# A change to a kernel

A Trainium2 kernel in raw Bass. Each change is traced through the code before it is run; then its result is given, and at the end why.

## The inputs

From the reference program:

~~~python
D_MODEL = 1024
BATCH = 1
SEQ = 512
DEPTH = 1
GRID_W = 64
CTX_LEN = 256
N_HEADS = 8
N_KV_HEADS = 2
HEAD_DIM = 64
GQA_GROUP = N_HEADS // N_KV_HEADS
ATT_WIDTH = N_HEADS * HEAD_DIM
KV_WIDTH = N_KV_HEADS * HEAD_DIM
CONV_WIDTH = D_MODEL - ATT_WIDTH
CONV_GROUPS = 8
CONV_K = 3
WINDOW = 128
BLOCK = 128
ROPE_THETA = 10000.0
N_EXPERTS = 16
EC_CAPACITY_FACTOR = 2
D_EXPERT = 1024
EPS = 1e-6
IN_WIDTH = ATT_WIDTH + 2 * KV_WIDTH + 3 * CONV_WIDTH
SPLIT_POINTS = [ATT_WIDTH, ATT_WIDTH + KV_WIDTH, ATT_WIDTH + 2 * KV_WIDTH,
                ATT_WIDTH + 2 * KV_WIDTH + CONV_WIDTH, ATT_WIDTH + 2 * KV_WIDTH + 2 * CONV_WIDTH]
DEPTH_2 = 2
N_MIXERS = 2
N_POOL_LAYERS = (DEPTH_2 + 1) // 2
N_MLA_LAYERS = DEPTH_2 // 2
POOL_WINDOWS = (2, 4, 8, 16)
N_POOL_GROUPS = len(POOL_WINDOWS)
POOL_GROUP = D_MODEL // N_POOL_GROUPS
N_HEADS_2 = D_MODEL // 128
QK_NOPE = 128
QK_ROPE = 64
QK_HEAD = QK_NOPE + QK_ROPE
V_HEAD = 128
Q_LORA = 3 * D_MODEL // 4
Q_BLOCK = 128
def setup_inputs(seed=0):
    out = dict(first_inputs(seed))
    for name, value in second_inputs(seed + 1).items():
        if name != "x":
            out[name + "_2"] = value
    return out
def setup_inputs(seed=0):
    import zlib
    import numpy as np
    out = dict(_drawn_inputs(seed))
    spreads = {}
    factors = {'ctx': 3.254,
     'b_ada': 4.1,
     'sink': 8.0,
     'g_ffn': 2.806,
     'mla_q_norm_2': 8.0,
     'mla_kv_norm_2': 7.184,
     'mla_q_head_norm_2': 8.0,
     'mla_k_head_norm_2': 8.0}
    for name, (base, spread) in spreads.items():
        noise = np.random.default_rng([zlib.crc32(name.encode()), seed]).standard_normal(out[name].shape)
        drawn = base * np.exp(spread * noise) if base else spread * noise
        out[name] = __import__('jax').numpy.asarray(drawn.astype(out[name].dtype))
    for name, factor in factors.items():
        out[name] = (out[name] * factor).astype(out[name].dtype)
    return out
~~~

## The kernel

This version passes the check below. Parts that the changes do not touch are left out, as marked.

~~~python
from contextlib import ExitStack
import numpy as np
import concourse.bass as bass
from concourse import mybir
F32 = mybir.dt.float32
F32R = mybir.dt.float32r
I32 = mybir.dt.int32
ALU = mybir.AluOpType
ACT = mybir.ActivationFunctionType
AX_X = mybir.AxisListType.X
P = 128
T = 512
C = 256
D = 1024
KD = D // P
H, HD = 8, 64
NB = T // P
# ... lines 18 to 29 left out
_names = [("c", KD), ("cctx", KD), ("b_ada", 48), ("g_mix", KD), ("g_ffn", KD), ("conv_w", 12), ("sink", H),
          ("ffn1a", KD), ("ffn2a", KD), ("ffn1b", KD), ("ffn2b", KD), ("mixa", KD), ("mixb", KD),
          ("pool_scale", KD), ("q_norm", KQ), ("kv_norm", KKV), ("qh_nope", 1), ("qh_rope", 1),
          ("kh_nope", 1), ("kh_rope", 1), ("g_final", KD)]
COL, NCOLS = {}, 0
for _n, _k in _names:
    COL[_n] = (NCOLS, _k)
    NCOLS += _k
_tables = [("ident", P), ("turn", P), ("lower", H), ("one_row", 15), ("two_rows", 14), ("slot", SLOTS), ("inv_freq", 1), ("rcount", 15)]
TAB, NTAB = {}, 0
for _n, _k in _tables:
    TAB[_n] = (NTAB, _k)
# ... lines 42 to 62 stand in the diff
        t[:, TAB[name][0]:TAB[name][0] + TAB[name][1]] = v
    put("ident", np.eye(P))
    turn = np.zeros((P, P), np.float32)
    for g in range(0, P, 64):
        for d in range(32):
# ... lines 68 to 70 left out
    put("lower", np.repeat((np.arange(P) < 64)[:, None], H, 1))
    one, two = np.zeros((P, 15), np.float32), np.zeros((P, 14), np.float32)
# ... lines 73 to 76 left out
    put("slot", np.arange(1, SLOTS + 1))
    inv = (np.float32(1) / np.power(np.float32(10000), np.arange(0, 64, 2, dtype=np.float32) / np.float32(64))).astype(np.float32)
    bits = inv.view(np.int32).copy()
    bits[[5, 27]] -= 2
    put("inv_freq", np.tile(bits.view(np.float32), 4)[:, None])
    put("rcount", 1.0 / np.arange(1, 16, dtype=np.float32))
    i, j = np.arange(P)[:, None], np.arange(P)[None, :]
    zero = np.zeros((P, P), np.float32)
    ahead, behind = np.where(j >= i, 0, MASKED), np.where(j <= i, 0, MASKED)
    window = np.concatenate([zero, zero, ahead, zero, behind, zero, zero, zero, behind], 1).astype(np.float32)
    causal = np.concatenate([zero, zero, zero, np.where(j <= i, 0, MASKED)], 1).astype(np.float32)
    inv16 = (np.float32(10000.0) ** (-np.arange(16, dtype=np.float32) / np.float32(16))).astype(np.float32)
    tok = np.arange(T)
    ang = np.concatenate([(tok // 64).astype(np.float32)[:, None] * inv16, (tok % 64).astype(np.float32)[:, None] * inv16], -1)
    rope = np.concatenate([np.tile(np.cos(ang).T, (4, 1)), np.tile(np.sin(ang).T, (4, 1))], 1).astype(np.float32)
    select = np.zeros((MH, MH + MH // 2, P), np.float32)
# ... lines 93 to 96 left out
def build(nc, A, out):
    st = ExitStack()
    with st:
        def sem(name):
            return st.enter_context(nc.semaphore(name))
        base = 16512
        def place(name, shape, dt, at):
            return nc.alloc_sbuf_tensor_at(name, shape, dt, offset=base + at)
        def up(n):
            return (n + 31) // 32 * 32
        KB = 1024
        TILE = T * 4
        X0, HH, HL, G = 0, 16 * KB, 32 * KB, 48 * KB
# ... lines 110 to 113 left out
        CO = TM + 11 * TILE
        x = place("x", [P, KD, T], F32, X0)
        hH = place("hH", [P, KD, T], F32R, HH)
# ... lines 117 to 128 left out
        tabs = place("tabs", [P, NTAB], F32, CO + up(NCOLS * 4))
# ... lines 130 to 134 left out
        stat = place("stat", [P, 64], F32, c2 + 544 + 256 + 96)
# ... lines 136 to 158 left out
        catH, catL = hH, hL
        ring = place("ring", [P, 2 * RING, 1024], F32, G + 24 * KB)
        xt = place("xt", [P, NB, D], F32, G)
# ... lines 162 to 164 left out
        xs = place("xs", [P, D], F32, G + 16 * KB)
# ... lines 166 to 172 left out
        yH = place("yH", [P, D], F32R, G + 16 * KB)
        yL = place("yL", [P, D], F32R, TM)
# ... lines 175 to 183 left out
        top = place("top", [E, 8, 8], F32, TM + 4 * TILE + 512)
        wr = place("wr", [P, KD, E], F32, c2 + 1408)
        wr_gain = place("wr_gain", [P, KD, E], F32, c2 + 1920)
        wr_shift = place("wr_shift", [P, KD, E], F32, c2 + 2432)
        shift_row = place("shift_row", [P, E], F32, c2 + 2944)
# ... lines 189 to 198 stand in the diff
        nL = place("nL", [P, KD, T], F32R, G + 34 * KB)
        oH, oL = nH, nL
        qn = place("qn", [P, MH, T], F32, G + 50 * KB)
        qr = place("qr", [P, 4, T], F32, G + 66 * KB)
        pT2 = [place("pT2a", [P, NB, T], F32, G + 74 * KB), place("pT2b", [P, NB, T], F32, TM)]
# ... lines 204 to 212 left out
        V2 = place("V2", [P, NB, D], F32, HL)
# ... lines 214 to 220 left out
        pb = [pair[i // 2][:, 512 * (i % 2):512 * (i % 2) + 512] for i in range(8)]
        def col(name, k=0):
            return cols[:, COL[name][0] + k:COL[name][0] + k + 1]
        def tab(name, n=None):
            a, k = TAB[name]
            return tabs[:, a:a + (n or k)]
# ... lines 227 to 238 left out
        strip_hi, strip_lo, strip_used = sem("strip_hi"), sem("strip_lo"), sem("strip_used")
        out_taken = sem("out_taken")
        sq_done, ssq_done, norm_summed = sem("sq_done"), sem("ssq_done"), sem("norm_summed")
        std_done, rstd_done = sem("std_done"), sem("rstd_done")
        x_normed, rstd_both = sem("x_normed"), sem("rstd_both")
        h_raw, h_hi, h_lo = sem("h_raw"), sem("h_hi"), sem("h_lo")
# ... lines 245 to 260 left out
        spare_landed = [sem(f"spare_landed{i}") for i in range(SPARE)]
        pick_ready, pickg_ready, pg_turned, pgT_ready = sem("pick_ready"), sem("pickg_ready"), sem("pg_turned"), sem("pgT_ready")
        gathered, xs_act, xs_dve, xs_turned = sem("gathered"), sem("xs_act"), sem("xs_dve"), sem("xs_turned")
        xsT_act, xsT_dve, sil_done, hid_done = sem("xsT_act"), sem("xsT_dve"), sem("sil_done"), sem("hid_done")
        hid_turned, hidT_act, hidT_dve = sem("hid_turned"), sem("hidT_act"), sem("hidT_dve")
# ... lines 266 to 273 stand in the diff
        k_made, keyed, v_made, valued = sem("k_made"), sem("keyed"), sem("v_made"), sem("valued")
        qsum_copied, qsum_turned, qstat_step, qstat_std, scale_ready = sem("qsum_copied"), sem("qsum_turned"), sem("qstat_step"), sem("qstat_std"), sem("scale_ready")
        out_stored = sem("out_stored")
        W_IN, W_OUT, FFN1A = 0, 18, 26
        NFFN = 2 * KF + 2 * KD
        POOL = FFN1A + NFFN
        FFN2A = POOL + 4
# ... lines 281 to 298 left out
        T_MQ = T_MIN + 9
        T_MOUT = T_MQ + 12
        T_FFN2B = T_MOUT + KD
        NX, NCTX, NH2, NFIN, N1A, NMA, N2A, N1B, NMB, NKL, NQL, N2B = range(12)
        KT = [KD] * 9 + [KKV, KQ, KD]
        WID = [T, C] + [T] * 10
# ... lines 305 to 337 left out
        def count(it, before, per, n):
            return before * per + n if it is None else it * per + (before * per + n)
        def shifted(n, it, by=4):
# ... lines 341 to 343 left out
        POOL_BANKS = ((1, 3, 4, 5), (0, 2, 6, 7))
        POOL_STRIP = (2, 3, 1, 0)
        SEQ = [2, 3, 4, 0, 1] + list(range(5, 18))
        K_AT, V_AT, Q_AT = 3, 4, {0: 0, 1: 1, 2: 2, 5: 3}
        ROT_AT = {2: 0, 3: 1, 4: 2, 5: 3, 6: 4}
        ROT_Q = [0, 1, 2, None, 3]
# ... lines 350 to 375 left out
        def _(sp):
            sp.dma_start(cols[:, :], A["cols"]).then_inc(cols_loaded, 16)
            def ada(a):
# ... lines 379 to 385 left out
                sp.dma_start(ada_tile(a), A["w_ada"][k * P:k * P + P, b * 1024:b * 1024 + 1024]).then_inc(ada_ready(a)[0], 16)
            def strip(n, src, it=None):
                if n >= STAGE:
                    sp.wait_ge(strip_lo, shifted(n - STAGE + 1, it))
                sp.dma_start(stage[:, n % STAGE, 0:width[n]], src).then_inc(strip_landed[n % STAGE], 16)
# ... lines 391 to 403 left out
            for a in range(16):
# ... lines 405 to 409 left out
                if a == 11:
                    sp.dma_start(tabs[:, :], A["tabs"][:, 0:NTAB]).then_inc(tabs_loaded, 16)
            strip(W_IN, A["w_in"][SEQ[0]])
            strip(W_IN + 1, A["w_in"][SEQ[1]])
            sp.dma_start(ctx[:, :, :], A["ctx"].rearrange("p (k t) -> p k t", k=KD)).then_inc(ctx_loaded, 16)
# ... lines 415 to 418 left out
            sp.dma_start(rope[:, :, :], A["rope"].rearrange("p (k t) -> p k t", k=2)).then_inc(rope_loaded, 16)
            sp.dma_start(wr[:, :, :], A["w_router"].rearrange("p (k e) -> p k e", k=KD)).then_inc(wr_loaded, 16)
            sp.wait_ge(mod_summed, 2)
            sp.dma_start(window[:, :], A["window"][:, 0:C + 3 * P]).then_inc(window_loaded, 16)
            sp.dma_start(window_first[:, :], A["window"][:, C + 3 * P:2 * C + 5 * P]).then_inc(window_loaded, 16)
# ... lines 424 to 428 left out
            def gate_tile(j):
                if j >= 2:
                    sp.wait_ge(ada_added, 24 + j - 1)
                sp.dma_start(gate_w[:, j % 2, :], A["w_ada"][j * P:j * P + P, 5 * 1024:6 * 1024]).then_inc(gate_landed[j % 2], 16)
# ... lines 433 to 445 left out
            def experts(d, it, slot):
                w = 2 * slot
                sp.dma_start(ring[:, w:w + 2, :], A["experts"][it, d].rearrange("p (e f) -> p e f", e=2)).then_inc(exp_landed[slot], 16)
            def spare_tile(i):
                sp.dma_start(spare[i][:, :, :], A["experts"][0, RING + i].rearrange("p (e f) -> p e f", e=2)).then_inc(spare_landed[i], 16)
# ... lines 451 to 458 left out
            sp.wait_ge(strip_used, FFN1A)
# ... lines 460 to 479 left out
                experts(d, PAIRS - 1, slot_of(d))
            sp.wait_ge(exp_used, LAST + 16)
            ffn_tiles(FFN1A, 0, None)
            ffn(FFN1A, 0, start=1)
# ... lines 484 to 490 stand in the diff
                strip(M_IN + n, A["mla_in"][LAT_ORDER[n]])
                if n == 4:
                    sp.wait_ge(strip_used, M_IN)
                    sp.dma_start(posi[:, :], A["positions"]).then_inc(pos_loaded, 16)
                    sp.dma_start(select[:, :, :], A["select"].rearrange("h (k p) -> h k p", p=P)).then_inc(select_loaded, 16)
            for n in range(2):
                strip(M_K + n, A["kv_up"][n])
            for n in range(12):
                strip(M_Q + n, A["q_up"][Q_ORDER[n]])
            for n in range(2):
                strip(M_V + n, A["kv_up"][2 + n])
            sp.wait_ge(h_lo, LO0[N2B])
            sp.dma_start(cmask[:, :], A["causal"]).then_inc(mask_loaded, 16)
            for n in range(8):
                strip(M_OUT + n, A["mla_out"][n])
# ... lines 506 to 509 left out
            sp.wait_ge(out_stored, 16 * KD)
        @block.gpsimd
        def _(pool):
            pool.memset(ones[:, :], 1.0).then_inc(ones_set, 1)
            pool.memset(eps[:, :], EPS).then_inc(ones_set, 1)
# ... lines 515 to 522 stand in the diff
        @block.scalar
        def _(act):
            def hi(n, it=None):
                if n >= N_STRIPS:
                    return
                landed = 16 * (n // STAGE + 1)
                act.wait_ge(strip_landed[n % STAGE], shifted(landed, it, 16))
                if FFN1A <= n < FFN1A + 2:
                    act.wait_ge(exp_used, LAST + 18)
                elif FFN1A + 2 <= n < FFN1A + 4 and it is None:
                    act.wait_ge(strip_used, FFN1A)
                elif n >= 2:
                    act.wait_ge(strip_used, shifted(n - 1, it))
                act.activation(halves(n)[0], stage[:, n % STAGE, 0:width[n]], ACT.Copy).then_inc(strip_hi, 1)
            def square(q, k, src):
                if SS0[q] + k >= 2:
                    act.wait_ge(ssq_done, SS0[q] + (k if k >= 2 else 0))
                act.activation(sq[:, (SQ0[q] + k) % 2, 0:WID[q]], src, ACT.Square).then_inc(sq_done, 1)
            def root(q, features, at=6):
# ... lines 542 to 545 left out
                act.activation(std[:, 0:WID[q]], pb[at][:, 0:WID[q]], ACT.Sqrt, bias=eps[:, 0:1], scale=1.0 / features)\
                   .then_inc(std_done, 1)
            def norm_hi(q, dst, shift=None):
                for k in range(KT[q]):
                    act.wait_ge(h_raw, RAW0[q] + k + 1)
                    src = hraw[:, (RAW0[q] + k) % 2, 0:WID[q]]
                    if shift is None:
                        ins = act.activation(dst[:, k, :], src, ACT.Copy)
                    else:
                        ins = act.activation(dst[:, k, :], src, ACT.Identity, bias=mod[:, shift + k:shift + k + 1])
                    ins.then_inc(h_hi, 1)
            def prepare(q, k, src, gain, it=None):
                g = k if it is None else it * 2 + k
                act.wait_ge(ssq_done, shifted(SS0[q] + k, it, 2) if k or it is not None else SS0[q])
                act.activation(sq[:, (SQ0[q] + k) % 2, :], src[:, g, :], ACT.Square).then_inc(sq_done, 1)
                a = COL[gain][0]
                scale = cols[:, a + k:a + k + 1] if it is None else cols[:, bass.ds(it * 2 + (a + k), 1)]
                dst = (nH if q == NQL else hH)[:, g, :]
                act.activation(dst, src[:, g, :], ACT.Copy, scale=scale).then_inc(h_hi, 1)
            def ffn(n0, t0, f, q):
                def inner(tile, it):
# ... lines 567 to 570 left out
                    act.activation(dst, gf[:, tile % 2, :], ACT.Copy).then_inc(g_hi, 1)
# ... lines 572 to 590 left out
                def added(m, it):
# ... lines 592 to 594 left out
                    else:
                        act.wait_ge(ssq_done, shifted(SS0[q1] + m, it, 2) if m or it is not None else SS0[q1])
                        src = x[:, m, :] if it is None else x[:, it * 2 + m, :]
                        act.activation(sq[:, (SQ0[q1] + m) % 2, :], src, ACT.Square).then_inc(sq_done, 1)
# ... lines 599 to 619 left out
            for half in range(2):
                act.activation(mod_row[:, half * 512:(half + 1) * 512], pb[half][0:2, :], ACT.Copy).then_inc(mod_rowed, 1)
# ... lines 622 to 624 left out
            for half in range(2, 4):
                act.activation(mod_row[:, half * 512:(half + 1) * 512], pb[half][0:2, :], ACT.Copy).then_inc(mod_rowed, 1)
            act.wait_ge(mod_ready, 2)
            act.wait_ge(gain_ready, 4)
            for k in range(KD):
                act.wait_ge(xn_done, k + 1)
                act.activation(hH[:, k, :], xn(k), ACT.Identity, bias=mod[:, k:k + 1], scale=gain1[:, k:k + 1]).then_inc(h_hi, 1)
# ... lines 632 to 634 left out
            def copy_out(s):
                if not by_copy(s):
                    return
                act.wait_ge(strip_used, s + 1)
                act.wait_ge(out_taken, s)
                ps = pb[bank(s)][:, :]
# ... lines 641 to 655 left out
            act.wait_ge(strip_used, 18)
            for k in range(4):
                act.wait_ge(out_taken, 9 + 3 * k)
                act.activation(catH[:, 4 + k, :], conv[:, k, :], ACT.Copy).then_inc(cat_hi, 1)
# ... lines 660 to 665 left out
            def att_turned(u):
# ... lines 667 to 670 left out
                if len(kv_tiles[n]) == 5:
                    act.activation(PT[:, j, 4, a * P:(a + 1) * P], pb[5][:, 0:P], ACT.Copy).then_inc(pt_fifth, 1)
                act.activation(PT[:, j, 0:4, a * P:(a + 1) * P],
                               pb[4 + 2 * (u % 2)][:, :].rearrange("p (k q) -> p k q", k=4), ACT.Copy).then_inc(pt_act, 1)
# ... lines 675 to 694 left out
            def token_out(k):
                act.wait_ge(x_turned, k + 1)
                act.activation(xt[:, :, k * P:(k + 1) * P], pb[4 + 2 * (k % 2)][:, :].rearrange("p (i f) -> p i f", i=NB), ACT.Copy)\
                   .then_inc(xt_ready, 1)
# ... lines 699 to 707 left out
            act.activation(stat[:, 16:20], pb[7][:, 0:NB], ACT.Sqrt, bias=eps[:, 0:1], scale=1.0 / D).then_inc(std_done, 1)
# ... lines 709 to 714 left out
            def tokens_out(it, p):
                act.wait_ge(gathered, count(it, p, 2, 1))
                act.activation(xs[:, 0:512], pb[6][:, :], ACT.Copy).then_inc(xs_act, 1)
            def tokens_turned(it, p):
                act.wait_ge(xs_turned, count(it, p, 2, 1))
                for k in range(4):
                    ins = act.activation(xsT[:, k, :], pb[2][:, k * P:(k + 1) * P], ACT.Identity, bias=mod[:, 24 + k:25 + k],
                                         scale=gain1[:, 16 + k:17 + k])
                ins.then_inc(xsT_act, 1)
            def silu(it, p):
                act.wait_ge(exp_used, count(it, p, 24, 16))
                for half in range(2):
                    act.activation(sil[:, half * 512:(half + 1) * 512], pb[half][:, :], ACT.Silu).then_inc(sil_done, 1)
            def hidden_turned(it, p):
                act.wait_ge(hid_turned, count(it, p, 2, 1))
                act.activation(hidT[:, 0:4, :], pb[0][:, :].rearrange("p (k s) -> p k s", k=4), ACT.Copy).then_inc(hidT_act, 1)
            def slot_gates(it, p):
                act.wait_ge(pg_turned, count(it, p, 1, 1))
                act.activation(pickgT[:, :], pb[6][:, :], ACT.Copy, accum_out=slot_gate).then_inc(pgT_ready, 1)
            def expert_out(it, p):
                act.wait_ge(exp_used, count(it, p, 24, 24))
                act.wait_ge(pgT_ready, count(it, p, 1, 1))
                for half in range(2):
                    act.activation(yH[:, half * 512:(half + 1) * 512], pb[4 + half][:, :], ACT.Copy, scale=slot_gate).then_inc(y_high, 1)
# ... lines 739 to 750 left out
            hi(FFN1A)
            hi(FFN1A + 1)
# ... lines 753 to 755 left out
            for k in range(KD):
                act.wait_ge(x_added, (PAIRS - 1) * KD + k + 1)
                act.activation(hH[:, k, :], x[:, k, :], ACT.Copy, scale=both_gains[:, k:k + 1]).then_inc(h_hi, 1)
                act.activation(squares[:, k, :], x[:, k, :], ACT.Square).then_inc(sq_done, 1)
                if k == 3:
                    hi(FFN1A + 2)
                if k == 5:
                    hi(FFN1A + 3)
            act.activation(stat[:, 24:25], eps[:, 0:1], ACT.Sqrt)
            hi(FFN1A + 4)
            act.wait_ge(norm_summed, NFIN + 1)
            act.activation(stat[:, 0:4], pb[7][:, 0:NB], ACT.Sqrt, bias=eps[:, 0:1], scale=1.0 / D).then_inc(std_done, 1)
            act.wait_ge(both_step, 2)
            act.activation(stat[:, 12:16], stat[:, 8:12], ACT.Sqrt, bias=eps[:, 0:1], scale=1.0 / D).then_inc(std_done, 1)
            ffn(*ffns[0])
            hi(POOL + 2)
# ... lines 772 to 790 stand in the diff
                hi(M_IN + j + 2)
                if j == 0:
                    root(NMB, D)
                act.wait_ge(out_taken, T_MIN + j + 1)
                if j < KKV:
# ... lines 796 to 803 left out
                if j >= 5:
                    prepare(NQL, j - 5, lat, "q_norm")
            for k in (4, 5):
                prepare(NQL, k, lat, "q_norm")
            def head_square(n, src):
# ... lines 809 to 812 left out
                act.activation(sq[:, n % 2, :], src, ACT.Square).then_inc(hq_sq, 1)
            def key_out(h):
# ... lines 815 to 817 left out
                else:
                    act.wait_ge(strip_used, M_K + g + 1)
                head_square(1 + h, pb[K_BANKS[g][m]][:, :])
                act.activation(kn[:, h, :], pb[K_BANKS[g][m]][:, :], ACT.Copy).then_inc(keyed, 1)
            def value_out(r):
# ... lines 823 to 825 left out
                else:
                    act.wait_ge(strip_used, M_V + g + 1)
                act.activation(V2[:, i, 512 * g:512 * g + 512], pb[V_BANKS[i]][:, :], ACT.Copy).then_inc(valued, 1)
            def qsum_out(group):
                act.wait_ge(hq_summed, (15, 21)[group])
                act.activation(qsum[group][:, :], pb[4 + group][0:4, :], ACT.Copy).then_inc(qsum_copied, 1)
# ... lines 832 to 871 left out
            def turn_out(u):
# ... lines 873 to 876 left out
                act.activation(pT2[h % 2][:, 0:b + 1, b * P:(b + 1) * P],
                               pb[2 + u % 2][:, 0:(b + 1) * P].rearrange("p (k q) -> p k q", q=P), ACT.Copy).then_inc(pt_act, 1)
            def head_out(h):
                act.wait_ge(pv_done, NB + h + 1)
                act.activation(oH[:, h, :], pb[4 + h % 2][:, :], ACT.Copy).then_inc(att_hi, 1)
# ... lines 882 to 893 left out
        def _(pe):
# ... lines 895 to 899 left out
            def weights(n, c, w=P):
                high, low = halves(n)
# ... lines 902 to 909 left out
            def whole(n, tile, kt, high, low, lows_of=None, heads_of=None):
# ... lines 911 to 918 left out
                mm.then_inc(strip_used, 1)
# ... lines 920 to 949 left out
            for s in range(2):
                feature(s, 6)
                feature(s, 7).then_inc(strip_used, 1)
            norm_sum(NCTX)
            for s in range(2, 18):
# ... lines 955 to 963 left out
                mm.then_inc(strip_used, 1)
                if s in ROT_AT:
                    r = ROT_AT[s]
                    src = kT[:, 0:T] if r == K_AT else qT[:, ROT_Q[r], :]
# ... lines 968 to 970 left out
                    pe.matmul(pb[4 + r % 2][:, :], tab("turn"), src, start=True, stop=True).then_inc(turned, 1)
# ... lines 972 to 1081 left out
            def gather(it, p):
                pe.wait_ge(pick_ready, count(it, p, 1, 1))
# ... lines 1084 to 1088 left out
            def turn_tokens(it, p):
                for half, copied in enumerate((xs_act, xs_dve)):
                    pe.wait_ge(copied, count(it, p, 1, 1))
# ... lines 1092 to 1095 left out
            def scatter(it, p, k):
                if k == 0:
                    pe.wait_ge(one_hot, count(it, p, 1, 1))
                if k % 4 == 0:
                    pe.wait_ge(y_low, count(it, p, 2, 1 + k // 4))
                if k >= 2:
                    pe.wait_ge(x_added, count(it, p, KD, k - 1))
                pe.matmul(pb[7 - k % 2][:, :], yH[:, k * P:(k + 1) * P], pickT[:, :], start=True, stop=False)
                pe.matmul(pb[7 - k % 2][:, :], yL[:, k * P:(k + 1) * P], pickT[:, :], start=False, stop=True).then_inc(scattered, 1)
            def weights_of(it, p, d):
# ... lines 1106 to 1113 left out
                pe.wait_ge(exp_landed[slot], count(it, p, 32, 16 * loads))
                return ring[:, 2 * slot:2 * slot + 2, :]
            def gate_up(it, p):
                for k in range(KD):
                    if k == 0:
                        pe.wait_ge(xsT_act, count(it, p, 1, 1))
                        pe.wait_ge(xsT_dve, count(it, p, 1, 1))
# ... lines 1121 to 1132 left out
            def turn_hidden(it, p):
                for half in range(2):
                    pe.wait_ge(hid_done, count(it, p, 2, half + 1))
# ... lines 1136 to 1139 left out
            def down(it, p):
                for k in range(8):
                    if k == 0:
                        pe.wait_ge(hidT_act, count(it, p, 1, 1))
                    if k == 4:
                        pe.wait_ge(hidT_dve, count(it, p, 1, 1))
# ... lines 1146 to 1152 left out
                    if k == 5:
                        pe.wait_ge(pickg_ready, count(it, p, 1, 1))
# ... lines 1155 to 1160 left out
            with pe.Fori(0, PAIRS - 1) as i:
# ... lines 1162 to 1166 left out
                pe.wait_ge(x_added, count(i, 0, KD, KD))
# ... lines 1168 to 1172 left out
            for k in range(KD):
                pe.wait_ge(h_lo, LO0[NFIN] + k + 1)
                for part in range(2):
                    mm = three(pb[bank(T_FFN1A) + part][:, :], weights(FFN1A + part, k * P), (hH[:, k, :], hL[:, k, :]), k == 0, k == KD - 1)
                    if k == KD - 1:
                        mm.then_inc(strip_used, 1)
# ... lines 1179 to 1195 left out
            def ffn(n0, t0, f, q):
                lows = LO0[q]
                def inner(tile, it, waits):
                    for part in range(2):
# ... lines 1200 to 1209 left out
                        mm.then_inc(strip_used, 1)
                def outer(m, it):
                    t = t0 + KF + m
                    for half in range(2):
# ... lines 1214 to 1221 left out
                        mm.then_inc(strip_used, 1)
# ... lines 1223 to 1235 left out
            def token_product(g):
                half = g // 2
                high, low = (w[:, (POOL + g) % 2, 0:4 * P].rearrange("p (m k c) -> p m k c", m=2, k=2) for w in (wH, wL))
                pe.wait_ge(strip_lo, POOL + g + 1)
                if g == 2:
                    pe.wait_ge(out_taken, T_POOL)
                for i in range(NB):
                    if g == 2 and i == 3:
                        pe.wait_ge(std_done, NMA + 1)
                    for k in range(2):
                        if i == 0:
                            pe.wait_ge(h_lo, LO0[NMA] + 2 * g + k + 1)
                        lhs = (hH[:, 2 * g + k, i * P:(i + 1) * P], hL[:, 2 * g + k, i * P:(i + 1) * P])
                        mm = three(pb[POOL_BANKS[half][i]][:, 256 * (g % 2):256 * (g % 2) + 256], lhs,
                                   (high[:, :, k, :], low[:, :, k, :]), k == 0, k == 1)
                mm.then_inc(strip_used, 1)
            def token_norm():
                pe.wait_ge(ssq_done, SS0[NMA] + KT[NMA] + 1)
                for i in range(NB):
                    mm = pe.matmul(pb[7][:, i:i + 1], ssq[:, i * P:(i + 1) * P], ones[:, 0:1], start=True, stop=True)
                mm.then_inc(norm_summed, 1)
            def window_mean(m):
# ... lines 1258 to 1278 stand in the diff
            token_norm()
            token_product(2)
            token_product(3)
            for m in range(KD):
# ... lines 1283 to 1285 left out
            for j in range(9):
                whole(M_IN + j, T_MIN + j, KD, hH, hL, lows_of=LO0[NMB] if j == 0 else None)
# ... lines 1288 to 1291 left out
            def turn(r, src):
# ... lines 1293 to 1300 left out
                pe.matmul(pb[7 - r % 2][:, :], tab("turn"), src, start=True, stop=True).then_inc(turned, 1)
# ... lines 1302 to 1324 left out
            def keys_of(g, m):
# ... lines 1326 to 1340 left out
                mm.then_inc(k_made if m < 3 else strip_used, 1)
            def queries(s):
# ... lines 1343 to 1355 left out
                mm.then_inc(strip_used, 1)
            def values_of(g, i):
# ... lines 1358 to 1368 left out
                mm.then_inc(v_made if i < 3 else strip_used, 1)
# ... lines 1370 to 1449 left out
        def _(dve):
            def lo(n, it=None):
                if n >= N_STRIPS:
                    return
                dve.wait_ge(strip_hi, shifted(n + 1, it))
                w = width[n]
                high, low = halves(n)
                dve.tensor_tensor(low, stage[:, n % STAGE, 0:w], high, ALU.subtract).then_inc(strip_lo, 1)
# ... lines 1458 to 1461 left out
            def add(q, k, it=None, src=None):
                dve.wait_ge(sq_done, shifted(SQ0[q] + k + 1, it, 2))
                dve.wait_ge(ssq_done, shifted(SS0[q] + k + 1, it, 2))
                w = WID[q]
                dve.tensor_tensor(ssq[:, 0:w], ssq[:, 0:w], sq[:, (SQ0[q] + k) % 2, 0:w] if src is None else src, ALU.add).then_inc(ssq_done, 1)
# ... lines 1467 to 1488 left out
            def lowered(q, k, src, gain, it=None):
                g = k if it is None else it * 2 + k
                a = COL[gain][0]
                scale = cols[:, a + k:a + k + 1] if it is None else cols[:, bass.ds(it * 2 + (a + k), 1)]
                high, low = (nH, nL) if q == NQL else (hH, hL)
# ... lines 1494 to 1574 left out
            for s in range(2, 18):
# ... lines 1576 to 1578 left out
                ps = pb[bank(s)][:, :]
# ... lines 1580 to 1661 left out
            def residual(n0, t0, q, gain, after=None):
                clear(q)
                for s in range(KD):
# ... lines 1665 to 1667 left out
                    ps = pb[bank(t0 + s)][:, :]
# ... lines 1669 to 1753 left out
            def tokens_out(it, p):
                dve.wait_ge(gathered, count(it, p, 2, 2))
                dve.tensor_copy(xs[:, 512:1024], pb[7][:, :]).then_inc(xs_dve, 1)
            def tokens_turned(it, p):
                dve.wait_ge(xs_turned, count(it, p, 2, 2))
# ... lines 1759 to 1762 left out
            def hidden(it, p):
                for half in range(2):
                    dve.wait_ge(sil_done, count(it, p, 2, half + 1))
                    c = half * 512
                    dve.tensor_tensor(hid[:, c:c + 512], sil[:, c:c + 512], pb[2 + half][:, :], ALU.mult).then_inc(hid_done, 1)
            def hidden_turned(it, p):
                dve.wait_ge(hid_turned, count(it, p, 2, 2))
                dve.tensor_copy(hidT[:, 4:8, :], pb[1][:, :].rearrange("p (k s) -> p k s", k=4)).then_inc(hidT_dve, 1)
            def expert_out(it, p):
                for half in range(2):
                    dve.wait_ge(y_high, count(it, p, 2, half + 1))
                    at = slice(half * 512, half * 512 + 512)
                    dve.scalar_tensor_tensor(out=yL[:, at], in0=pb[4 + half][:, :], scalar=slot_gate, in1=yH[:, at],
                                             op0=ALU.mult, op1=ALU.subtract).then_inc(y_low, 1)
                for k in range(KD):
                    dve.wait_ge(scattered, count(it, p, KD, k + 1))
# ... lines 1779 to 1785 left out
            def one_hots(it, p):
                dve.wait_ge(pgT_ready, count(it, p, 1, 1))
# ... lines 1788 to 1791 left out
            with dve.Fori(0, PAIRS - 1) as i:
                dve.wait_ge(gathered, count(i, 0, 2, 2))
# ... lines 1794 to 1806 left out
            def both(k):
                dve.wait_ge(h_hi, HI0[NFIN] + k + 1)
                dve.scalar_tensor_tensor(out=hL[:, k, :], in0=x[:, k, :], scalar=both_gains[:, k:k + 1], in1=hH[:, k, :],
                                         op0=ALU.mult, op1=ALU.subtract).then_inc(h_lo, 1)
# ... lines 1811 to 1850 left out
            def ffn(n0, t0, f, q):
                def inner(tile, it):
                    dve.wait_ge(strip_used, shifted(n0 + 2 * tile + 2, it))
# ... lines 1854 to 1862 left out
                    dve.tensor_tensor(gL[:, g, :], gf[:, s, :], gH[:, g, :], ALU.subtract).then_inc(g_lo, 1)
# ... lines 1864 to 1892 left out
                def outer(m, it):
                    dve.wait_ge(strip_used, shifted(d0 + 2 * m + 2, it))
# ... lines 1895 to 1901 left out
                def down(e, it):
                    lo(d0 + e + 2, it)
                    lo(d0 + e + 3, it)
                    outer(e // 2, it)
                    lo(d0 + e + 4, it)
                    lo(d0 + e + 5, it)
                    outer(e // 2 + 1, it)
                with dve.Fori(0, KD // 2 - 1) as i:
                    down(0, i)
                down(2 * KD - 4, None)
            ffn(*ffns[0])
            lo(POOL + 2)
            lo(POOL + 3)
# ... lines 1915 to 1940 stand in the diff
            rest = 2 * np.pi - 6.28125
            second = float(np.float32(np.floor(rest * 2 ** 20) / 2 ** 20))
            third = float(np.float32(rest - second))
            magic = 1.5 * 2.0 ** 23
            def angles_turns():
# ... lines 1946 to 1950 left out
                dve.tensor_scalar(turns[:, :], ang[:, :], float(1 / (2 * np.pi)), magic, ALU.mult, ALU.add).then_inc(angle, 1)
                dve.wait_ge(angle, 3)
                dve.tensor_scalar(turns[:, :], turns[:, :], -magic, None, ALU.add).then_inc(angle, 1)
            def angles_rest():
# ... lines 1955 to 1959 left out
                pi = float(np.nextafter(np.float32(np.pi), np.float32(0)))
# ... lines 1961 to 1965 left out
                dve.tensor_scalar(turns[:, :], turns[:, :], -1.0, float(np.float32(np.pi / 2)), ALU.mult, ALU.add).then_inc(angle, 1)
            k_gain = stat[:, 56:57]
            for j in range(9):
                s = LAT_ORDER[j]
                lo(M_IN + j + 2)
# ... lines 1971 to 1974 left out
                dve.wait_ge(strip_used, M_IN + j + 1)
# ... lines 1976 to 1980 left out
                if j == 3:
                    angles_rest()
                    dve.wait_ge(out_taken, T_MIN + 3)
                    dve.tensor_scalar(krope[:, :], lat[:, 8, :], col("kh_rope"), None, ALU.mult).then_inc(gained, 1)
                    dve.tensor_tensor(k_gain, col("qh_nope"), col("kh_nope"), ALU.mult).then_inc(gained, 1)
# ... lines 1986 to 1995 left out
            def head_scale(h):
                dve.wait_ge(spread, h + 1)
                ps = pb[6 + h % 2]
# ... lines 1999 to 2001 left out
                dve.tensor_tensor(kr[part, h, :], krope[part, :], ps[part, :], ALU.mult).then_inc(hq_out, 1)
# ... lines 2003 to 2026 left out
            for s in range(12):
# ... lines 2028 to 2031 left out
                dve.wait_ge(strip_used, M_Q + s + 1)
                ps = pb[bank(T_MQ + s)][:, :]
                if s in Q_ROPE:
                    dve.tensor_scalar(qr[:, Q_ROPE[s], :], ps, col("qh_rope"), None, ALU.mult).then_inc(out_taken, 1)
                else:
                    dve.tensor_copy(qn[:, Q_NOPE[s], :], ps).then_inc(out_taken, 1)
# ... lines 2038 to 2071 left out
            for u in range(MH * NB + LAG + 3):
# ... lines 2073 to 2079 left out
                if head_at(u - LAG - 3) is not None:
                    h = head_at(u - LAG - 3)
                    dve.wait_ge(att_hi, NB + h + 1)
                    dve.tensor_tensor(oL[:, h, :], pb[4 + h % 2][:, :], oH[:, h, :], ALU.subtract).then_inc(att_lo, 1)
            residual(M_OUT, T_MOUT, N2B, lambda m: ones[:, 0:1], "ffn2b")
            ffn(*ffns[3])
def kernel(**inputs):
# ... lines 2087 to 2133 left out
    tabs, window, causal, rope, select = shape_tables()
# ... lines 2135 to 2168 left out
~~~

## The check

Each version is built for the chip and then run in the instruction-level simulator with its race detector on. The run must end, and the outputs must be finite and agree with the reference within bounds. A version can fail by a data race, a semaphore race, a deadlock, NaN or inf, wrong values, a read of memory that it has not written, or a refusal by the build. The simulator fills memory that was never written with NaN and refuses most reads of bytes that still belong to an earlier tile.

## Change 1, to the kernel above

~~~diff
--- before.py
+++ after.py
@@ -42,21 +42,16 @@
     NTAB += _k
 WINDOWS = (2, 4, 8, 16)
 EDGE = 16
-BAND_FIRST, BAND_REST, BAND_BEFORE, BAND_LOW = 0, 4 * P, 8 * P, 8 * P + 4 * EDGE
-NBAND = 8 * P + 8 * EDGE
+SPAN = P + EDGE
+NBAND = 8 * SPAN
 def window_means():
-    i, j = np.arange(P)[:, None], np.arange(P)[None, :]
-    first, rest, before, low = [], [], [], []
+    i, j = np.arange(P)[:, None], np.arange(SPAN)[None, :]
+    tables = []
     for w in WINDOWS:
         inside = (i <= j) & (j < i + w)
-        count = np.minimum(np.arange(P) + 1, w).astype(np.float32)
-        whole = (inside / count - (i == j)).astype(np.float32)
-        high = (whole.view(np.int32) & np.int32(-4096)).view(np.float32)
-        first.append(high)
-        low.append((whole - high)[:, 0:EDGE])
-        rest.append((inside / np.float32(w) - (i == j)).astype(np.float32))
-        before.append((((j + P) < i + w) / np.float32(w)).astype(np.float32)[:, 0:EDGE])
-    return np.concatenate(first + rest + before + low, 1).astype(np.float32)
+        for count in (np.minimum(np.arange(SPAN) + 1, w).astype(np.float32), np.float32(w)):
+            tables.append((inside / count - (i == j)).astype(np.float32))
+    return np.concatenate(tables, 1).astype(np.float32)
 def shape_tables():
     t = np.zeros((P, NTAB), np.float32)
     def put(name, v):
@@ -189,10 +184,10 @@
         assert base + c2 + 3008 <= 229368
         gH = place("gH", [P, KF, T], F32R, G)
         gL = place("gL", [P, KF, T], F32R, G + KF * TILE)
-        tokH = place("tokH", [P, NB, D], F32R, G)
-        tokL = place("tokL", [P, NB, D], F32R, G + 16 * KB)
-        band_raw = place("band_raw", [P, NBAND], F32, G + 32 * KB)
-        band = place("band", [P, NBAND], F32R, G + 37 * KB)
+        tok = place("tok", [P, NB, D], F32, G)
+        band = place("band", [P, NBAND], F32, G + 37 * KB)
+        zero = place("zero", [1, P + T], F32R, G + 42 * KB)
+        squares2 = place("squares2", [P, KD, T], F32, G + 56 * KB)
         lat = place("lat", [P, 9, T], F32, G)
         kr = place("kr", [P, MH, T], F32, G)
         nH = place("nH", [P, KD, T], F32R, G + 18 * KB)
@@ -266,8 +261,8 @@
         y_high, y_low, scattered, x_added = sem("y_high"), sem("y_low"), sem("scattered"), sem("x_added")
         one_hot = sem("one_hot")
         final_added, both_step, both_spread = sem("final_added"), sem("both_step"), sem("both_spread")
-        band_loaded, band_ready = sem("band_loaded"), sem("band_ready")
-        tok_hi, tok_lo, pooled = sem("tok_hi"), sem("tok_lo"), sem("pooled")
+        band_loaded, zero_set = sem("band_loaded"), sem("zero_set")
+        tok_act, tok_dve, pooled = sem("tok_act"), sem("tok_dve"), sem("pooled")
         pos_loaded, mask_loaded, angle, sines = sem("pos_loaded"), sem("mask_loaded"), sem("angle"), sem("sines")
         hq_sq, hq_summed, hq_std, hq_rstd, hq_out = sem("hq_sq"), sem("hq_summed"), sem("hq_std"), sem("hq_rstd"), sem("hq_out")
         kr_cleared, gained, select_loaded, spread = sem("kr_cleared"), sem("gained"), sem("select_loaded"), sem("spread")
@@ -484,7 +479,7 @@
             for n in range(4):
                 strip(POOL + n, A["pool_w"][POOL_STRIP[n]])
             sp.wait_ge(strip_used, POOL)
-            sp.dma_start(band_raw[:, :], A["tabs"][:, NTAB:NTAB + NBAND]).then_inc(band_loaded, 16)
+            sp.dma_start(band[:, :], A["tabs"][:, NTAB:NTAB + NBAND]).then_inc(band_loaded, 16)
             ffn(FFN2A, 1)
             ffn(FFN1B, 2)
             for n in range(9):
@@ -515,8 +510,8 @@
             pool.wait_ge(mod_summed, 2)
             pool.memset(kZ[64:128, 0, :], 0.0).then_inc(kz_cleared, 1)
             pool.memset(kZ[0:64, 1, :], 0.0).then_inc(kz_cleared, 1)
-            pool.wait_ge(band_loaded, 16)
-            pool.tensor_copy(band[:, :], band_raw[:, :]).then_inc(band_ready, 1)
+            pool.wait_ge(strip_used, POOL)
+            pool.memset(zero[:, :], 0.0).then_inc(zero_set, 1)
             pool.wait_ge(h_lo, LO0[N2B])
             pool.wait_ge(sq_done, SQ0[N2B])
             pool.memset(kr[:, :, :], 0.0).then_inc(kr_cleared, 1)
@@ -772,19 +767,21 @@
             hi(POOL + 3)
             act.wait_ge(norm_summed, NMA + 1)
             act.activation(stat[:, 0:NB], pb[7][:, 0:NB], ACT.Sqrt, bias=eps[:, 0:1], scale=1.0 / D).then_inc(std_done, 1)
-            def token_hi(half):
+            def token_out(half):
                 act.wait_ge(strip_used, POOL + 2 * half + 2)
                 act.wait_ge(rstd_done, NMA + 1)
-                for i in range(NB):
-                    act.activation(tokH[:, i, 512 * half:512 * half + 512], pb[POOL_BANKS[half][i]][:, :], ACT.Copy,
-                                   scale=stat[:, NB + i:NB + i + 1]).then_inc(tok_hi, 1)
-            token_hi(0)
+                for i in range(2):
+                    act.activation(tok[:, i, 512 * half:512 * half + 512], pb[POOL_BANKS[half][i]][:, :], ACT.Copy,
+                                   scale=stat[:, NB + i:NB + i + 1]).then_inc(tok_act, 1)
+            token_out(0)
             hi(POOL + 4)
-            token_hi(1)
-            hi(POOL + 5)
+            token_out(1)
             for m in range(KD):
                 act.wait_ge(out_taken, T_POOL + m + 1)
-                prepare(N2A, m, x, "ffn2a")
+                act.activation(hH[:, m, :], x[:, m, :], ACT.Copy, scale=col("ffn2a", m)).then_inc(h_hi, 1)
+                act.activation(squares2[:, m, :], x[:, m, :], ACT.Square).then_inc(sq_done, 1)
+                if m == 2:
+                    hi(POOL + 5)
             ffn(*ffns[1])
             ffn(*ffns[2])
             for j in range(9):
@@ -1258,21 +1255,15 @@
                 g, half = m // 2, m // 4
                 ps = pb[POOL_BANKS[half][m % 4]]
                 if m % 4 == 0:
-                    pe.wait_ge(band_ready, 1)
-                    pe.wait_ge(tok_lo, NB * (half + 1))
-                before = band[:, BAND_BEFORE + EDGE * g:BAND_BEFORE + EDGE * (g + 1)]
+                    pe.wait_ge(band_loaded, 16)
+                    pe.wait_ge(zero_set, 1)
+                    pe.wait_ge(tok_act, 2 * (half + 1))
+                    pe.wait_ge(tok_dve, 2 * (half + 1))
+                pe.matmul(ps[:, :], zero[:, 0:P], zero[:, P:P + T], start=True, stop=False)
                 for i in range(NB):
-                    c = (BAND_REST if i else BAND_FIRST) + P * g
-                    high, low = tokH[:, i, m * P:(m + 1) * P], tokL[:, i, m * P:(m + 1) * P]
-                    pe.matmul(ps[:, i * P:(i + 1) * P], high, band[:, c:c + P], start=True, stop=False)
-                    pe.matmul(ps[:, i * P:(i + 1) * P], low, band[:, c:c + P], start=False, stop=False)
-                    edge = ps[:, i * P:i * P + EDGE]
-                    if i == 0:
-                        c = BAND_LOW + EDGE * g
-                        mm = pe.matmul(edge, high, band[:, c:c + EDGE], start=False, stop=True)
-                    else:
-                        pe.matmul(edge, tokH[:, i - 1, m * P:(m + 1) * P], before, start=False, stop=False)
-                        mm = pe.matmul(edge, tokL[:, i - 1, m * P:(m + 1) * P], before, start=False, stop=True)
+                    n = SPAN if i < NB - 1 else P
+                    c = SPAN * (2 * g + min(i, 1))
+                    mm = pe.matmul(ps[:, i * P:i * P + n], tok[:, i, m * P:(m + 1) * P], band[:, c:c + n], start=False, stop=(i == NB - 1))
                 mm.then_inc(pooled, 1)
             token_product(0)
             token_product(1)
@@ -1915,26 +1906,26 @@
             dve.wait_ge(std_done, NMA + 1)
             dve.reciprocal(stat[:, NB:2 * NB], stat[:, 0:NB]).then_inc(rstd_done, 1)
             clear(N2A)
-            def token_lo(half):
+            def token_out(half):
+                dve.wait_ge(strip_used, POOL + 2 * half + 2)
                 dve.wait_ge(rstd_done, NMA + 1)
-                for i in range(NB):
-                    dve.wait_ge(tok_hi, NB * half + i + 1)
-                    dve.scalar_tensor_tensor(out=tokL[:, i, 512 * half:512 * half + 512], in0=pb[POOL_BANKS[half][i]][:, :],
-                                             scalar=stat[:, NB + i:NB + i + 1], in1=tokH[:, i, 512 * half:512 * half + 512],
-                                             op0=ALU.mult, op1=ALU.subtract).then_inc(tok_lo, 1)
-            token_lo(0)
+                for i in range(2, NB):
+                    dve.tensor_scalar(tok[:, i, 512 * half:512 * half + 512], pb[POOL_BANKS[half][i]][:, :], stat[:, NB + i:NB + i + 1], None,
+                                      ALU.mult).then_inc(tok_dve, 1)
+            token_out(0)
             lo(POOL + 4)
-            token_lo(1)
-            lo(POOL + 5)
+            token_out(1)
             for m in range(KD):
                 dve.wait_ge(pooled, m + 1)
                 dve.scalar_tensor_tensor(out=x[:, m, :], in0=pb[POOL_BANKS[m // 4][m % 4]][:, :], scalar=col("pool_scale", m),
                                          in1=x[:, m, :], op0=ALU.mult, op1=ALU.add).then_inc(out_taken, 1)
                 if m:
-                    add(N2A, m - 1)
                     lowered(N2A, m - 1, x, "ffn2a")
-            add(N2A, KD - 1)
+                if m == 3:
+                    lo(POOL + 5)
             lowered(N2A, KD - 1, x, "ffn2a")
+            for k in range(KD):
+                add(N2A, k, src=squares2[:, k, :])
             ffn(*ffns[1])
             ffn(*ffns[2])
             whole_turn = float(np.float32(6.28125))
~~~

### Trace

1. The hunks, in order.
- `window_means`: four `w`, two tables each, width SPAN=144.
- Placement: `tokH`, `tokL`, `band_raw` and the F32R `band` go. `tok` F32 at G, `band` F32 at G+37K, `zero` F32R [1,640] at G+42K and `squares2` at G+56K come.
- Semaphores: `band_ready`, `tok_hi`, `tok_lo` become `zero_set`, `tok_act`, `tok_dve`.
- SP: the DMA writes `band` directly.
- Pool: the copy becomes a memset of `zero`.
- ACT: token blocks 0 and 1, then `hH` and `squares2`; `hi(POOL + 5)` moves to m==2.
- PE: a zero matmul per bank, then four fp32 matmuls.
- DVE: token blocks 2 and 3, adds moved to the end, `lo(POOL + 5)` moved to m==3.

2. Table width. Formerly 8*128+8*16=1152; now 8*144=1152. The DMA slice `NTAB:NTAB + NBAND` keeps its width. The host packing is left out, but the returned shape is still [128,1152].

3. Do the tables give the mean? Tables are appended as [counted, plain] for each w, so `SPAN * (2 * g + min(i, 1))` gives 0 for g=0,i=0; 144 for g=0,i=1..3; 864 and 1008 for g=3. Source row 127 with w=16 reaches j=142, below 144. For i=0 the count is min(j+1,w), which is w at j>=128. Diagonal -1 appears once, in the source's own block. Blocks write columns 0:144, 128:272, 256:400 and 384:512. The last block uses n=128 and stays inside the bank. Feature block m uses g=m//2, two blocks of 128 per pool group. The arithmetic agrees with the removed version.

4. PSUM bits. `pe.matmul(ps[:, :], zero[:, 0:P], zero[:, P:P + T], start=True, stop=False)` has K=1, M=128, N=512. The Trainium skill's PSUM page says the first flag clears the bank's bits and the write sets them for its columns. All 512 columns in four quadrants then hold 0 with the bit set, so every `start=False` product adds, overlapped edges included. `stop` on the last block has no hardware effect by the same page. No second group opens in the bank, because each m of a half has its own bank.

5. Who writes the operands before the first read? `zero`: `pool.memset(zero[:, :], 0.0).then_inc(zero_set, 1)`, awaited by PE at m=0. `band`: the DMA increments by 16 and PE waits for 16, the full value. `tok`: ACT increments twice per half, DVE twice; PE waits for 2 and 2 at m=0, 4 and 4 at m=4. Blocks 0,1 and 2,3 together fill `tok[:, 0:4, ...]`. No element is left unwritten.

6. Old occupants. Do `band`, `zero`, `tok` or `squares2` overwrite live `gH`/`gL`? SP and Pool wait `strip_used, POOL`; ACT and DVE wait `strip_used, POOL + 2`. All FFN1A products precede those increments, and PE's products had to follow the ACT and DVE writes of their operands. Extents: `tok` 0-16K, `band` 37-41.5K, `zero` 42-44.5K, `squares2` 56-72K past G, all disjoint. Could stage or weight buffers lie there? Later `qn` occupies G+50K..66K and `qr` G+66K..74K while strips still stream, so that span is not strip space.

7. Bank hand-over. Half 0 lives in banks 1,3,4,5; ACT reads 1,3 and DVE reads 4,5, so they never share one. PE writes half 1 in 0,2,6,7 meanwhile. Window mean m=0 rewrites bank 1 after tok_act>=2 and tok_dve>=2, thus after all four reads. At m=4 the values 4 and 4 cover banks 0,2,6,7. The removed `tok_hi` wait had given DVE its link to PE; the new `dve.wait_ge(strip_used, POOL + 2 * half + 2)` replaces it. The scale in `stat` is covered by `rstd_done` on both engines.

8. x, hH and hL. At m, DVE waits pooled>=m+1 and updates x[m]; ACT waits `out_taken, T_POOL + m + 1` before both reads. PE has passed all token products, so overwriting `hH[:, m, :]` has no live reader. `lowered` body is partly left out, its call is unchanged in arguments. Removing `add` before it drops waits on `sq_done` and `ssq_done`. The `h_hi` pairing remains the natural producer link, though the `lowered` wait itself is not printed.

9. Sums. ACT increments `sq_done` eight times as before. `add(N2A, k, src=squares2[:, k, :])` waits sq_done SQ0+k+1 and ssq_done SS0+k+1 for k=0..7. ACT no longer writes `sq`, so dropping its `ssq_done` wait loses nothing there. When the next FFN writes `gL` over `squares2`, DVE does it after its own adds and after its wait on `std_done`, which follows the last add through `ssq_done` and `norm_summed`. ACT's `gH` writes come from `gf`, whose producer lines are left out; PE reads of `tok` and `band` precede the FFN's own products.

10. Can the moved strips deadlock? `hi(POOL + 5)` waits strip_used>=POOL+4, given by token product 3, which precedes window mean 0. It runs after out_taken T_POOL+3, supplied by DVE at m=2. DVE's `lo(POOL + 5)` at m=3 waits for that strip_hi, and ACT needs nothing from DVE beyond m=2 to reach it. `lo(POOL + 4)` waits for ACT's `hi(POOL + 4)`, placed after ACT's first token_out. PE at m=3 does not need strip POOL+5 in the printed lines. The order closes; three PE loop lines are left out.

11. Operand legality. fp32 stationary with fp32 moving already occurs in `tab("turn")`; both `tok` and `band` are F32. The zero matmul has F32R on both sides. A Pool memset of an F32R tensor is the new form here; the Trainium skill does not say whether it is refused. DVE reads one PSUM tensor and a pointer scalar, which is allowed.

12. Weighing. No wrong count, uncovered element or lost order appears. The riskiest new access is the F32R `zero` operand, ordered by `pe.wait_ge(zero_set, 1)`, with build acceptance of its memset as the residual doubt. Second is `squares2`, ordered by `sq_done` and, for its overwrite, by DVE's wait on `std_done`. The forecast is a pass.

Verdict before the run: it passes the check (chance of passing: 77 in 100).

### Result

The version was refused by the build.

~~~text
AssertionError: memset: ap has dtype dt.float32r, which MEMSET cannot write (the compiler back end fails NEFF generation with NCC_IXCG864, an ISA check); memset a float32 bitcast of the access pattern instead, ap.bitcast(dt.float32), which fills it with the constant's float32 bits (a float32r matmul truncates the low 12 mantissa bits of whatever the tile holds)
  line 2156, in kernel: build(nc, handles, out)
  line 506, in build: @block.gpsimd
  line 514, in _: pool.memset(zero[:, :], 0.0).then_inc(zero_set, 1)
~~~

## Trying a fix

Step 11 left open whether a Pool memset of an F32R tensor is accepted; the message settles it. `pool.memset(zero[:, :], 0.0)` hands MEMSET a float32r access pattern, which it cannot write. The repair must fill the same bytes through a float32 bitcast and keep `zero` F32R for the matmul.

~~~diff
--- before.py
+++ after.py
@@ -512,5 +512,5 @@
             pool.memset(kZ[0:64, 1, :], 0.0).then_inc(kz_cleared, 1)
             pool.wait_ge(strip_used, POOL)
-            pool.memset(zero[:, :], 0.0).then_inc(zero_set, 1)
+            pool.memset(zero[:, :].bitcast(F32), 0.0).then_inc(zero_set, 1)
             pool.wait_ge(h_lo, LO0[N2B])
             pool.wait_ge(sq_done, SQ0[N2B])
~~~

The access pattern is now float32, so the refusal no longer applies, and 0.0 has all bits clear, so a float32r reading of it is still exactly zero. Address, count and the `zero_set` order stay. The residual risk is a fault that the build refusal hid: a build rule on the matmul that reads float32r bytes written as float32, the mixing of float32r and fp32 products in one bank, or a race in the moved sums. Chance of passing: 72 in 100.

The patched version passed the check.

The run confirms that the build accepts the bitcast memset and that the check finds no further fault; the patched version was not run on a chip. The patch cures the fault: `zero` gets the same zeros and stays F32R for the matmul. It gives up no overlap and no part of the change, and adds no wait. The sentence before the patch that the repair "must" use a bitcast is too strict: the old `pool.tensor_copy(band[:, :], band_raw[:, :])`, which filled an F32R tensor from an F32 one, passed the check and shows another way to fill such a tensor. The other printed Pool memsets passed as they stand and need no mending.

## Why change 1 failed

The deciding rule comes from the build's message: a memset may not be given a float32r access pattern, while a float32 bitcast of the same bytes is allowed. Before the change the Pool queue filled the F32R `band` with a `tensor_copy`, a different instruction, and no F32R `zero` existed, so these lines never met the rule. Building stops at the refused line, before any simulation.

On a chip. The build refuses this version, so no program exists and nothing reaches a chip.

The trace in hindsight. Step 11 reached the exact instruction: "A Pool memset of an F32R tensor is the new form here". Step 12 then forecast a pass with this as "residual doubt". The assumption was that a form with no printed objection would build. The printed code gave a warning: the F32R tensors whose writers are printed (among them `hH`, `yH`, `yL`, `gL`, `oH`, `oL`, the old `tokH`, `tokL` and `band`) are filled by `activation`, `tensor_tensor`, `scalar_tensor_tensor` or `tensor_copy`, and `kr`, a memset tensor whose placement is printed, is F32. That is a warning, not proof.

Step 6 closed the strip question by where `qn` and `qr` lie later, which is indirect evidence for bytes used earlier. Step 2 recounts correctly: 8*128+8*16 = 8*144 = 1152. The patched version passed with the accesses of steps 3 to 10 unchanged, apart from the bitcast in the memset that step 5 quotes, which covers the same bytes.

To carry over. When a change adds a memset, check the dtype of the access pattern it is given: a float32r pattern is refused by the build, and a float32 bitcast of the same bytes is accepted.
